# A change to a kernel

A Trainium2 kernel in raw Bass. Each change is traced through the code before it is run; then its result is given, and at the end why.

## The inputs

From the reference program:

~~~python
D_MODEL = 1024
BATCH = 1
SEQ = 256
DEPTH = 2
N_HEADS = 16
HEAD_DIM = D_MODEL // N_HEADS
N_KV_GROUPS = 4
HEADS_PER_GROUP = N_HEADS // N_KV_GROUPS
N_BRANCH = 3
CMP_LEN = 32
CMP_STRIDE = 16
CMP_HIDDEN = 4 * HEAD_DIM
SLC_LEN = 64
SLC_TOP_N = 16
WINDOW = 512
Q_BLOCK = 64
D_FF = 2816
CONV_WIDTH = 3
RMS_EPS = 1e-6
NEG_INF = -1e30
FORCE_SCORE = 1e30
CHUNK = 128
RET_HEADS = 4
RET_QK_DIM = 128
RET_V_DIM = 256
RET_QK_WIDTH = RET_HEADS * RET_QK_DIM
RET_V_WIDTH = RET_HEADS * RET_V_DIM
GMLP_GROUPS = 4
GMLP_WIDTH = D_MODEL
GMLP_GROUP_DIM = GMLP_WIDTH // GMLP_GROUPS
POOL_WINDOWS = (2, 4, 8, 16)
POOL_GROUPS = 4
POOL_WIDTH = D_MODEL
POOL_GROUP_DIM = POOL_WIDTH // POOL_GROUPS
BRANCH_WIDTH = D_MODEL
D_FF_2 = 4 * D_MODEL
N_MOD = 6
ROPE_BASE = 10000.0
EPS = 1e-6
SPLITS = (RET_QK_WIDTH, RET_QK_WIDTH, RET_V_WIDTH, RET_V_WIDTH,
          GMLP_WIDTH, GMLP_WIDTH, POOL_WIDTH, N_BRANCH * D_MODEL)
_drawn_inputs = setup_inputs
def setup_inputs(seed=0):
    out = dict(first_inputs(seed))
    for name, value in second_inputs(seed + 1).items():
        if name != "x":
            out[name + "_2"] = value
    return out
def setup_inputs(seed=0):
    import zlib
    import numpy as np
    out = dict(_drawn_inputs(seed))
    spreads = {}
    factors = {'ada_b': 2.719,
     'kv_norm_g': 2.944,
     'kv_ada_b': 8.0,
     'cmp_pos': 3.071,
     'b_ada_2': 3.435,
     'norm1_2': 8.0,
     'norm2_2': 6.572,
     'bs_gmlp_2': 4.803,
     'vnorm_gmlp_2': 26.484,
     'b_pool_2': 43.888,
     'pool_scale_2': 4.109,
     'final_norm_2': 7.955}
    for name, (base, spread) in spreads.items():
        noise = np.random.default_rng([zlib.crc32(name.encode()), seed]).standard_normal(out[name].shape)
        drawn = base * np.exp(spread * noise) if base else spread * noise
        out[name] = jnp.asarray(drawn.astype(out[name].dtype))
    for name, factor in factors.items():
        out[name] = (out[name] * factor).astype(out[name].dtype)
    return out
~~~

## The kernel

This version passes the check below. Parts that the changes do not touch are left out, as marked.

~~~python
from contextlib import ExitStack
import numpy as np
import concourse.bass as bass
from concourse import mybir
F32 = mybir.dt.float32
F32R = mybir.dt.float32r
I32 = mybir.dt.int32
ALU = mybir.AluOpType
ACT = mybir.ActivationFunctionType
AX = mybir.AxisListType
P = 128
D = 1024
T = 256
KT = D // P
DEPTH = 2
D_FF = 2816
FFN_STEPS = D_FF // 256
# ... lines 18 to 20 left out
R = HEADS // GROUPS
# ... lines 22 to 24 left out
RING = 4
SBUF_TOP = 229344 // 32 * 32
CHUNK = 2048
SLABS = 6
# ... lines 29 to 33 left out
_at = 0
CH = {}
for _name, _n in (("ffn00", 3 * FFN_STEPS), ("conv_in", 12), ("conv_out", 4), ("ffn01", 3 * FFN_STEPS),
# ... lines 37 to 39 left out
                  ("mix1", 48), ("mix1_out", 4), ("ff1", 2 * FF2_STEPS)):
    CH[_name] = _at
    _at += _n
N_CHUNKS = _at
FFN_SEQ = [("in", 0), ("in", 1), ("in", 2)] + [x_ for j in range(FFN_STEPS - 3) for x_ in (("out", j), ("in", j + 3))] + \
# ... lines 45 to 56 stand in the diff
                  ("ff0", FF2_STEPS), ("ff1", FF2_STEPS)):
    HID0[_name] = _at
    _at += _n
VEC = {}
# ... lines 61 to 69 left out
def tables():
    f = np.float32
    ident = np.eye(P, dtype=f)
    ones = np.full((P, P), 1.0 / D, f)
    base = np.concatenate([ident, ones, np.ones((P, 1), f)], 1)
# ... lines 75 to 110 left out
        self.sem, self.key, self.seen, self.n = sem, key, seen, 0
    def __call__(self, ins, mark=None):
# ... lines 113 to 117 left out
def build(nc, I, out, at):
    seen = {}
    ctx = ExitStack()
    with ctx:
        def sb(name, shape, dt=F32):
            return ctx.enter_context(nc.sbuf_tensor(name, shape, dt))
        def sem(name):
            return ctx.enter_context(nc.semaphore(name))
        whi = [sb(f"whi{i}", [P, CHUNK], F32R) for i in range(RING)]
        ring_at = [SBUF_TOP - 4 * CHUNK * (i + 1) for i in range(RING)]
        raw = [nc.alloc_sbuf_tensor_at(f"raw{i}", [P, CHUNK], F32, offset=ring_at[i]) for i in range(RING)]
        wlo = [nc.alloc_sbuf_tensor_at(f"wlo{i}", [P, CHUNK], F32R, offset=ring_at[i]) for i in range(RING)]
        adaw = sb("adaw", [P, 2 * D])
        crow = sb("crow", [P, D])
# ... lines 132 to 134 left out
        oph = {"A": wide[:, :, 0:T], "B": sb("opB_hi", [P, KT, T], F32R)}
        opl = {"A": sb("opA_lo", [P, KT, T], F32R), "B": sb("opB_lo", [P, KT, T], F32R)}
        tmp8 = sb("tmp8", [P, KT, T])
        gact = sb("gact", [P, 2, T])
        hidf = sb("hidf", [P, 2, T])
        base = sb("base", [P, 257])
        ident, onesD, one = base[:, 0:128], base[:, 128:256], base[:, 256:257]
        vec = sb("vecs", [P, N_VEC])
        fresh = sb("fresh", [P, 64])
        mod = sb("mod", [P, 256])
        scl = sb("scl", [P, 11 * 8])
        gat = sb("gat", [P, 10 * 8])
        epsc = sb("epsc", [P, 1])
        epsq = sb("epsq", [P, 1])
        tokn = sb("tokn", [P, 4])
        sd = sb("sd", [P, T])
        rstd = sb("rstd", [P, T])
        rsty = sb("rsty", [P, T])
        accy = sb("accy", [P, 2, T])
        accx = sb("accx", [P, T])
        zt = sb("zt", [P, 4, T])
        zb = sb("zb", [P, 4])
        warm = sb("warm", [P, 1])
        osd = sb("osd", [P, 8])
        MIX = 10240
        mix = sb("mix", [P, MIX])
        PA = ctx.enter_context(nc.psum_tensor("PA", [P, 4, T], F32))
        PB = ctx.enter_context(nc.psum_tensor("PB", [P, 4, T], F32))
        PY = ctx.enter_context(nc.psum_tensor("PY", [P, 8, T], F32))
        PS = {"A": PA, "B": PB, "Y": PY}
        flat = {k: v[:].rearrange("p a b -> p (a b)") for k, v in PS.items()}
        def V(name, i=0, n=KT):
            return vec[:, VEC[name] + i:VEC[name] + i + n]
        raw_ready = [sem(f"raw_ready{i}") for i in range(RING)]
        hi_ready = sem("hi_ready")
        lo_ready = sem("lo_ready")
        multiplied = sem("multiplied")
        ada_ready = [sem(f"ada_ready{i}") for i in range(SLABS)]
        first_ready = [sem(f"first_ready{i}") for i in range(SLABS)]
        ada_used = sem("ada_used")
        crow_in = sem("crow_in")
        crow_again = sem("crow_again")
        act_made = sem("act_made")
# ... lines 178 to 184 stand in the diff
        cmp_in = sem("cmp_in")
        b2_in = sem("b2_in")
        lay_in = sem("lay_in")
        swapped = sem("swapped")
        out_done = sem("out_done")
        steps = {"T": sem("tensor_step"), "S": sem("scalar_step"), "V": sem("vector_step"), "G": sem("gpsimd_step")}
        def need(eng, key, mark):
            eng.wait_ge(steps[key], at[key, mark])
        def area(o, n):
            if o < MIX:
                assert o + n <= MIX, (o, n)
# ... lines 196 to 201 stand in the diff
        UNITS = [(ic, a, r) for a in range(2) for ic in range(2) for r in range(R)]
        def score_at(n_, x_):
            return PA[:, x_, 0:(UNITS[n_][0] + 1) * P]
        def turn_at(n_):
# ... lines 206 to 208 left out
        def head_at(n_):
            b_ = 1 if n_ < 4 else n_ % 2
# ... lines 211 to 256 left out
        slab = [adaw[:, D * i:D * i + D] for i in range(2)] + [area(MIX + 2 * D + D * i, D) for i in range(4)]
        ADA0, RUN, _n = {}, {}, 0
# ... lines 259 to 263 left out
        assert _n == 256 and sum(RUN["ff1"]) == 256
        BLOCKS = [(8 * b, V("ada_b", 8 * b, 8)) for b in range(9)] + [(144 + 8 * b, V("kv_ada_b", 8 * b, 8)) for b in range(2)] + \
            [(72 + 8 * b, V("ada_b", 72 + 8 * b, 8)) for b in range(9)] + [(160 + 8 * b, V("b_ada_2", 8 * b, 8)) for b in range(12)]
        SL = [g % SLABS for g in range(256)]
        BEFORE = [max([h for h in range(g) if SL[h] == SL[g]], default=-1) for g in range(256)]
# ... lines 269 to 274 stand in the diff
        def ada_count(g):
            return sum(1 for h in range(16, g + 1) if SL[h] == SL[g])
        SUB = {}
        for l in range(2):
# ... lines 279 to 291 left out
        def A_(s):
            return scl[:, SUB[s]["i"] * 8:SUB[s]["i"] * 8 + 8]
        def B_(s):
            return mod[:, SUB[s]["shift"]:SUB[s]["shift"] + 8]
# ... lines 296 to 299 left out
        def src_ffn_in(w, j, half):
            return [(wv(w)[:, 4 * half:4 * half + 4, bass.ds(two * D_FF + j, 256)], t * 1024, 4) for t, two in ((0, 0), (1, 1))]
# ... lines 302 to 304 left out
            return [(wv(w)[:, k0 + 4 * q:k0 + 4 * q + 4, bass.ds(c0, 256)], q * 1024, 4) for q in range(2)]
        def src_out(w, row):
            return [(w[bass.ds(row + P * q, P), :], q * 1024, 1) for q in range(2)]
        def src_gates(w):
# ... lines 309 to 314 stand in the diff
            return k * 256 + m * 128
        def tile_out(k, m):
            return k * 1024 + m * 128
        block = ctx.enter_context(nc.Block())
        @block.sync
        def _(sp):
            def chunk(c, src):
                slot = c % RING
                if c >= RING:
                    sp.wait_ge(multiplied, c - (RING - 1))
                for ap, o_, k in src:
                    dst = raw[slot][:, o_:o_ + k * ap.shape[-1]]
                    sp.dma_start(dst if len(ap.shape) == 2 else t3(dst, k), ap).then_inc(raw_ready[slot], 16)
            def first_ada(tiles):
# ... lines 329 to 335 stand in the diff
                    p_ = c0 + FFN_AT[kind, j]
                    if name == "ffn01" and (kind, j) == ("in", 5):
                        sp.wait_ge(multiplied, CH["conv_out"] + 4)
                        sp.dma_start(tnsa, I["t_nsa"]).then_inc(nsa_in, 16)
                        sp.dma_start(pos2, I["cmp_pos2"]).then_inc(cmp_in, 16)
                        w2 = I["cmp_w2"].rearrange("k (m p) d -> k p m d", p=P)
                        for u in range(2):
                            sp.dma_start(w2k[:, :, 64 * u:64 * u + 64], w2[0]).then_inc(cmp_in, 16)
                        sp.dma_start(w2v, w2[1]).then_inc(cmp_in, 16)
                    if name == "ffn11" and (kind, j) == ("in", 4):
                        sp.wait_ge(multiplied, CH["nsa_out"] + 4)
                        sp.dma_start(tb2, I["t_b2"]).then_inc(b2_in, 16)
                        sp.dma_start(posi.bitcast(I32), I["positions"].partition_broadcast(P)).then_inc(b2_in, 16)
# ... lines 349 to 368 stand in the diff
            for k in range(4):
                chunk(CH["conv_out"] + k, src_out(I["a_w_out"], 256 * k))
            ffn("ffn01", I["ffn_w_in"][0, 1], I["ffn_w_out"][0, 1])
            for g in range(3):
# ... lines 373 to 386 left out
            for l in range(2):
                c = CH[f"mix{l}"]
                for g in range(12):
                    for h in range(2):
                        chunk(c + 2 * g + h, src_in512(I["w_in_2"][l], 512 * g, h))
                    if g == 0:
                        sp.wait_ge(ada_used, sum(RUN[("ffn11", "ff0")[l]]))
                    if g == 9:
                        if l == 1:
                            need(sp, "V", "b0.branch_done")
                        sp.dma_start(wT.rearrange("p g t -> p (g t)"), I["ws"][l]).then_inc(lay_in, 16)
                        sp.dma_start(bs, I["bs"][l:l + 1].partition_broadcast(P)).then_inc(lay_in, 16)
                        sp.dma_start(wpool.rearrange("p (g k n) -> p g k n", g=4, k=2).rearrange("p g k n -> p (g k) n"),
                                     I["w_pool"][l].rearrange("(g p) n -> p g n", p=P)).then_inc(lay_in, 16)
# ... lines 401 to 418 left out
        def _(pe):
            S = Steps(steps["T"], "T", seen)
            freed = {}
            def take(buf):
                if buf in freed:
                    s, v = freed.pop(buf)
                    pe.wait_ge(s, v)
            def by(buf, key, mark):
                freed[buf] = (steps[key], at[key, mark])
            def mm3(o_, c_slot, woff, X2, rhs, start, stop):
                xh, xl = X2
                w1, w2_ = whi[c_slot][:, woff:woff + P], wlo[c_slot][:, woff:woff + P]
                nc.tensor.matmul(o_, w1, rhs(xh), start=start, stop=False, skip_group_check=True)
                nc.tensor.matmul(o_, w1, rhs(xl), start=False, stop=False, skip_group_check=True)
                return nc.tensor.matmul(o_, w2_, rhs(xh), start=False, stop=stop, skip_group_check=True)
            def chunk(c, slot, ps, tile, kts, ms, op, k_first, k_last, before=None, tag=None):
                pe.wait_ge(lo_ready, c + 1)
                for kk, k in enumerate(kts):
                    if before:
                        before(k)
                    for m in range(ms):
                        last = mm3(ps[:, m, :], slot, tile(kk, m), (oph[op], opl[op]),
                                   lambda t_, k=k: t_[:, k, :], k == k_first and m % 2 == 0, k == k_last)
                        if tag and k == k_last and m in (1, 3, 5):
                            S(last, f"{tag}.bank{m // 2}")
                last.then_inc(multiplied, 1)
# ... lines 445 to 465 left out
                        last = nc.tensor.matmul(o_[:, 0:T], whi[slot][:, w_], opl["A"][:, k, :], start=False, stop=k == KT - 1,
                                                skip_group_check=True)
# ... lines 468 to 479 left out
                        last = nc.tensor.matmul(flat["A"][:, 512 * h + 260:512 * h + 260 + P], onesD, accx[:, P * h:P * h + P],
                                                start=True, stop=True, skip_group_check=True)
                    S(last, f"{sub}.ssq")
                return products
            def out_rows(c, kts, op, k0, first, final, tag=None):
                pe.wait_ge(lo_ready, c + 1)
                slot = c % RING
                for a_, b_ in [(kk, m) for kk in range(2) for m in range(KT)] if tag is None else \
                        [(kk, 2 * q + m) for q in range(4) for kk in range(2) for m in range(2)]:
                    last = mm3(PY[:, b_, :], slot, tile_out(a_, b_), (oph[op], opl[op]), lambda t_, k=k0 + a_: t_[:, k, :],
                               first and a_ == 0 and b_ % 2 == 0, final and a_ == 1)
                    if tag and a_ == 1 and b_ in (1, 3, 5):
                        S(last, f"{tag}.y{b_ // 2}")
                last.then_inc(multiplied, 1)
# ... lines 494 to 499 left out
            def idle(n):
                for _ in range(n):
                    nc.tensor.matmul(flat["A"][:, 0:P], ident, onesD, start=True, stop=True)
# ... lines 503 to 525 left out
                            chunk(p_ + h, (p_ + h) % RING, PS[buf], tile_ffn_in, range(4 * h, 4 * h + 4), 4, "A", 0, 7,
                                  lo_of(tag) if j == (2 if z else 0) else None)
                        freed[buf] = (hid_made, h0 + j + 1)
            def ff2(l, tag):
                c0 = CH[f"ff{l}"]
                h0 = HID0[f"ff{l}"]
                for kind, j in FF2_SEQ:
# ... lines 533 to 541 left out
                        zchunk(p_, zbanks("AB" if j < 2 else "Y")[2 * (j % 2):2 * (j % 2) + 2], tile_in256, range(8), tag,
                               xnorm(tag) if j == 1 else None, j == 3)
                        if j != 2:
                            by("ABYY"[j], "V", f"{tag}.z{j}")
                    else:
                        buf = "AB"[j % 2]
                        take(buf)
                        chunk(p_, p_ % RING, PS[buf], tile_in256, range(8), 2, "A", 0, 7, lo_of(tag) if j == 4 else None)
                        freed[buf] = (act_made, h0 + j + 1)
            def boundary(sub, nsub):
                take("A")
                if not sub.startswith("b"):
                    take("B")
                    need(pe, "V", f"{sub}.acc")
                    for i in range(3):
                        if i == 1:
                            need(pe, "S", f"{sub}.ysq3")
                        sq = tmp8[:, 5 + i, :] if i else accy[:, 0, :]
# ... lines 560 to 570 left out
                elif nsub == "fin":
                    take("B")
                    need(pe, "V", "fin.acc")
                    for k in range(3, KT):
                        if k > 3:
                            need(pe, "S", f"fin.sq{k}")
                        sq = tmp8[:, k, :] if k > 3 else accx
                        for h in range(2):
                            last = nc.tensor.matmul(PB[:, 2, h:h + 1], sq[:, P * h:P * h + P], one, start=k == 3 and h == 0,
                                                    stop=k == KT - 1, skip_group_check=True)
                    S(last, "fin.ssq")
                    need(pe, "V", "fin.diag")
# ... lines 583 to 595 stand in the diff
                for g, bufs in enumerate(("AB", "Y")):
                    for n_ in bufs:
                        take(n_)
                    zgroup(c + 2 * g, bufs, tile_in512, sub, xnorm(sub) if g == 1 else None)
# ... lines 600 to 602 left out
            for g in range(2, 6):
                buf = "AB"[g % 2]
# ... lines 605 to 615 left out
            for kv in range(2):
                buf = "BA"[kv]
# ... lines 618 to 629 left out
            for kv in range(2):
                need(pe, "V", f"blo{kv}")
                for h in range(2):
                    c = CH["cmp"] + 2 * kv + h
                    pe.wait_ge(lo_ready, c + 1)
                    for k in range(8):
                        for m in range(2):
                            last = mm3(PA[:, 2 * kv + m, 0:60], c % RING, tile_in256(k, m), (bh, bl),
                                       lambda t_, kk=8 * h + k, kv=kv: t_[:, (kv * 16 + kk) * 60:(kv * 16 + kk) * 60 + 60],
# ... lines 639 to 646 left out
                        last = nc.tensor.transpose(flat["Y"][:, (n_ * 4 + jc * 2 + a) * P:(n_ * 4 + jc * 2 + a + 1) * P],
                                                   vtmp[br][:, a, jc * P:jc * P + P], ident)
# ... lines 649 to 667 left out
            zgroup(c, "AB", tile_in512, "11")
# ... lines 669 to 724 left out
                zchunk(c + 4, zbanks("Y"), tile_in512, range(k, k + 1), "11", at_=k - 4, done=k == KT - 1)
# ... lines 726 to 728 left out
                    last = mm3(PY[:, m, :], (co + k // 2) % RING, tile_out(k % 2, m), (oph["B"], opl["B"]), lambda t_: t_[:, k, :],
                               k == 0 and m % 2 == 0, k == KT - 1)
                return last
            def first_piece(k):
                zchunk(c + 3, zbanks("Y"), tile_in512, range(k, k + 1), "11", at_=k, done=k == 3)
# ... lines 734 to 739 left out
                last = nc.tensor.transpose(flat["B"][:, ic * 48:ic * 48 + 48], gfm[0:48, ic * P:ic * P + P], ident[0:48, 0:48])
# ... lines 741 to 760 left out
                last = nc.tensor.transpose(flat["B"][0:64, 512 + r * P:512 + r * P + P],
                                           pc32[:, 0, 4 * r:4 * r + 2, :].rearrange("p h n -> p (h n)"), ident)
# ... lines 763 to 788 left out
                        last = nc.tensor.transpose(flat["Y"][0:64, 1024 + r * P:1024 + r * P + P],
                                                   pc32[:, 1, 4 * r:4 * r + 2, :].rearrange("p h n -> p (h n)"), ident)
# ... lines 791 to 799 left out
                            last = nc.tensor.transpose(flat["Y"][:, 1024 + (ic * 4 + r) * P:1024 + (ic * 4 + r + 1) * P],
                                                       pc32[:, ic, 4 * r:4 * r + 4, :].rearrange("p h n -> p (h n)"), ident)
# ... lines 802 to 936 left out
        def _(act):
            S = Steps(steps["S"], "S", seen)
            nxt = [0]
            AC = nc.scalar.activation
# ... lines 941 to 946 left out
            def prep_to(c):
                while nxt[0] < min(c, N_CHUNKS):
                    prep(nxt[0], 384 if nxt[0] == CH["nsa_in"] + 2 else CHUNK)
                    nxt[0] += 1
# ... lines 951 to 960 left out
            def load_table(func):
                act.wait_ge(steps["S"], S.n)
                S(AC(warm[:], epsc[:], func))
# ... lines 964 to 1015 left out
            def ffn(name, tag, z):
# ... lines 1017 to 1020 left out
                def high(j):
                    act.wait_ge(hid_made, h0 + j + 1)
                    if j >= 2:
                        act.wait_ge(multiplied, c0 + FFN_AT["out", j - 2] + 1)
                    b_ = 2 * (j % 2)
                    AC(oph["B"][:, b_:b_ + 2, :], hidf[:], ACT.Copy).then_inc(hid_hi, 1)
                for kind, j in FFN_SEQ:
# ... lines 1028 to 1051 left out
                    else:
# ... lines 1053 to 1055 left out
                        AC(gact[:], PS["AB"[j % 2]][:, 0:2, :], ACT.Silu).then_inc(act_made, 1)
                        prep_to(p_ + 5)
                    high(j)
            def ff2(l, tag):
                c0 = CH[f"ff{l}"]
                h0 = HID0[f"ff{l}"]
                def high(j):
                    act.wait_ge(act_made, h0 + j + 1)
                    if j >= 4:
                        act.wait_ge(multiplied, c0 + FF2_AT["out", j - 4] + 1)
                    b_ = 2 * (j % 4)
                    AC(oph["B"][:, b_:b_ + 2, :], gact[:], ACT.Square).then_inc(hid_hi, 1)
                    act.wait_ge(hid_lo, h0 + j)
                    AC(hidf[:], gact[:], ACT.Square).then_inc(hid_made, 1)
                for kind, j in FF2_SEQ:
# ... lines 1071 to 1085 left out
                    act.wait_ge(hid_made, h0 + j)
                    act.wait_ge(hid_hi, h0 + j)
                    if j < 4:
                        for m in range(2):
                            i_ = AC(gact[:, m, :], zt[:, 2 * (j % 2) + m, :], ACT.Relu, bias=zb[:, 2 * (j % 2) + m:2 * (j % 2) + m + 1])
                        i_.then_inc(act_made, 1)
                    else:
                        AC(gact[:], PS["AB"[j % 2]][:, 0:2, :], ACT.Relu).then_inc(act_made, 1)
                    high(j)
# ... lines 1095 to 1116 stand in the diff
            xroot("01")
            prep_to(c + 5)
            for g in range(2):
                zcopy(f"conv{g}", [cb_[:, 4 * g + m, :] for m in range(4)])
# ... lines 1121 to 1293 left out
        def _(dve):
            S = Steps(steps["V"], "V", seen)
            nxt = [0]
            TT, STT, TS = nc.vector.tensor_tensor, nc.vector.scalar_tensor_tensor, nc.vector.tensor_scalar
            def own(v):
                dve.wait_ge(steps["V"], v)
            def settle():
                dve.wait_ge(steps["V"], S.n)
            def split(slot, w=CHUNK):
                TT(wlo[slot][:, 0:w], raw[slot][:, 0:w], whi[slot][:, 0:w].bitcast(F32), ALU.subtract).then_inc(lo_ready, 1)
            def prep_to(c):
                while nxt[0] < min(c, N_CHUNKS):
                    dve.wait_ge(hi_ready, nxt[0] + 1)
                    split(nxt[0] % RING, 384 if nxt[0] == CH["nsa_in"] + 2 else CHUNK)
                    nxt[0] += 1
            ran = [0]
# ... lines 1310 to 1321 stand in the diff
                dve.wait_ge(ada_used, g0 + n)
                for b in range(g0 // 8, (g0 + n) // 8):
                    m0, bias = BLOCKS[b]
                    v = S(TT(mod[:, m0:m0 + 8], fresh[:, 8 * (b % 8):8 * (b % 8) + 8], bias, ALU.add))
                own(v)
                for s_ in SCALES[name]:
                    sh = SUB[s_]["shift"]
                    v = S(STT(A_(s_), mod[:, sh + 8:sh + 16], 1.0, SUB[s_]["g_pre"], ALU.add, ALU.mult), f"{name}.mod")
                for s_ in GATES[name]:
                    sh = SUB[s_]["shift"]
                    if SUB[s_]["g_post"] is not None:
                        v = S(STT(G_(s_), mod[:, sh + 16:sh + 24], SUB[s_]["w"], SUB[s_]["g_post"], ALU.mult, ALU.mult),
                              f"{s_}.gate")
                    else:
                        v = S(TS(G_(s_), mod[:, sh + 16:sh + 24], 1.0, None, ALU.mult))
                own(v)
# ... lines 1338 to 1341 left out
            def pre(sub, src, after=None):
                def low(k):
                    need(dve, "S", f"{sub}.hi{k}")
                    S(STT(opl["A"][:, k, :], src[:, k, :], B_(sub)[:, k:k + 1], oph["A"][:, k, :].bitcast(F32),
                          ALU.add, ALU.subtract), f"{sub}.lo{k}")
# ... lines 1347 to 1366 left out
            def widened(nsub):
                own(S(nc.vector.tensor_copy(wide[:, :, T:T + 1], B_(nsub).unsqueeze(2))))
                S(TT(wide[:, :, T + 1:ZC], B_(nsub).unsqueeze(2), wide[:, :, T:T + 1].bitcast(F32), ALU.subtract), f"{nsub}.wide")
# ... lines 1370 to 1374 left out
                def low(k):
                    need(dve, "S", f"{nsub}.zhi{k}")
                    S(STT(opl["A"][:, k, :], x[:, k, :], A_(nsub)[:, k:k + 1], oph["A"][:, k, :].bitcast(F32),
                          ALU.mult, ALU.subtract), f"{nsub}.zlo{k}")
# ... lines 1379 to 1431 left out
                def some(p_):
                    ada_to(r0 + ffn_due(name, p_ - c0))
                def low(j):
                    dve.wait_ge(hid_hi, h0 + j + 1)
                    b_ = 2 * (j % 2)
                    TT(opl["B"][:, b_:b_ + 2, :], hidf[:], oph["B"][:, b_:b_ + 2, :].bitcast(F32), ALU.subtract).then_inc(hid_lo, 1)
# ... lines 1438 to 1507 left out
            def ff2(l, tag):
# ... lines 1509 to 1511 left out
                def some(p_):
                    ada_to(r0 + ff2_due(f"ff{l}", p_ - c0))
                def zev(j):
                    dve.wait_ge(multiplied, c0 + j + 1)
                    if j >= 2:
                        dve.wait_ge(act_made, h0 + j - 1)
                    ps = flat["ABYY"[j]][:, 1024 * (j == 3):1024 * (j == 3) + 1024].rearrange("p (m e) -> p m e", e=512)
                    b_ = 2 * (j % 2)
                    S(TT(zt[:, b_:b_ + 2, :], ps[:, :, 0:T], rstd[:].unsqueeze(1).broadcast_to([P, 2, T]), ALU.mult))
                    S(nc.vector.tensor_reduce(zb[:, b_:b_ + 2], ps[:, :, T:ZC], AX.X, ALU.add), f"{tag}.z{j}")
                def hid(j):
                    dve.wait_ge(hid_made, h0 + j + 1)
                    b_ = 2 * (j % 4)
                    TT(opl["B"][:, b_:b_ + 2, :], hidf[:], oph["B"][:, b_:b_ + 2, :].bitcast(F32), ALU.subtract).then_inc(hid_lo, 1)
# ... lines 1526 to 1539 left out
                for kind, j in FF2_SEQ[4:]:
                    p_ = c0 + FF2_AT[kind, j]
                    if kind == "out":
# ... lines 1543 to 1545 left out
                            some(p_)
                        elif j == FF2_STEPS - 2:
                            ada_to(r0 + rn)
                            mods(f"ff{l}")
                        continue
# ... lines 1551 to 1572 stand in the diff
            inverse("01")
            zevac("conv0", "AB")
            prep_to(c + 5)
            pre("01", tmp8, c + 6)
            need(dve, "S", "conv0")
# ... lines 1578 to 1892 left out
        def _(pool):
            S = Steps(steps["G"], "G", seen)
            def acc_x(nsub):
                for k in range(1, KT):
                    need(pool, "S", f"{nsub}.sq{k}")
                    if k > 1:
                        pool.wait_ge(steps["G"], S.n)
                    S(pool.tensor_tensor(accx[:], tmp8[:, 0, :] if k == 1 else accx[:], tmp8[:, k, :], ALU.add), f"{nsub}.acc")
            sent = [16]
            def ada_send(n):
                while sent[0] < n:
                    g = sent[0]
# ... lines 1905 to 1910 stand in the diff
            def ada_with(name, due, last):
                c0, r0 = CH[name], RUN[name][0]
                for p in range(last + 1):
                    if r0 + due(name, p) > sent[0]:
                        pool.wait_ge(multiplied, c0 + max(1, p - 3))
# ... lines 1916 to 1923 stand in the diff
                ada_send(RUN["conv"][0] + 2 * i + 2)
            acc_x("02")
            ada_ffn("ffn01")
            S(pool.memset(vcmp, 0.0), "vpad")
# ... lines 1928 to 1934 left out
            pool.wait_ge(ada_used, ADA0["ffn11"][0])
            pool.dma_start(crow[:], I["c_rows"][1:2].partition_broadcast(P)).then_inc(crow_again, 16)
# ... lines 1937 to 1967 left out
    adat = np.concatenate([w[l, :, v].T.reshape(KT, P, D) for w, l, vs in (
        (ada, 0, range(9)), (kva, 0, range(2)), (ada, 1, range(9)), (ad2, 0, range(6)), (ad2, 1, range(6)))
        for v in vs])
# ... lines 1971 to 1992 left out
        ins = {n: nc.dram_tensor(n, v.shape, mybir.dt.from_np(v.dtype), kind="ExternalInput").ap() for n, v in dram.items()}
# ... lines 1994 to 2004 left out
~~~

## The check

Each version is built for the chip and then run in the instruction-level simulator with its race detector on. The run must end, and the outputs must be finite and agree with the reference within bounds. A version can fail by a data race, a semaphore race, a deadlock, NaN or inf, wrong values, a read of memory that it has not written, or a refusal by the build. The simulator fills memory that was never written with NaN and refuses most reads of bytes that still belong to an earlier tile.

## Change 1, to the kernel above

~~~diff
--- before.py
+++ after.py
@@ -45,12 +45,17 @@
     [("out", j) for j in range(FFN_STEPS - 3, FFN_STEPS)]
 FF2_SEQ = [("in", j) for j in range(5)] + [x_ for j in range(FF2_STEPS - 5) for x_ in (("out", j), ("in", j + 5))] + \
     [("out", j) for j in range(FF2_STEPS - 5, FF2_STEPS)]
-FFN_AT, FF2_AT = {}, {}
-for _seq, _places, _in in ((FFN_SEQ, FFN_AT, 2), (FF2_SEQ, FF2_AT, 1)):
+HEAD = 4
+FIRST_SEQ = [("head", 0), ("in", HEAD), ("in", HEAD + 1)] + \
+    [x_ for j in range(FFN_STEPS - HEAD - 2) for x_ in (("out", j), ("in", j + HEAD + 2))] + \
+    [("out", j) for j in range(FFN_STEPS - HEAD - 2, FFN_STEPS)]
+FFN_AT, FF2_AT, FIRST_AT = {}, {}, {}
+for _seq, _places, _in in ((FFN_SEQ, FFN_AT, 2), (FF2_SEQ, FF2_AT, 1), (FIRST_SEQ, FIRST_AT, 2)):
     _at = 0
     for _x in _seq:
         _places[_x] = _at
-        _at += _in if _x[0] == "in" else 1
+        _at += {"in": _in, "out": 1, "head": KT}[_x[0]]
+FIRST_TILES = [t_ for k in range(KT) for t_ in (KT + k, k)]
 HID0 = {}
 _at = 0
 for _name, _n in (("ffn00", FFN_STEPS), ("ffn01", FFN_STEPS), ("ffn10", FFN_STEPS), ("ffn11", FFN_STEPS),
@@ -178,7 +183,7 @@
         hid_made = sem("hid_made")
         hid_hi = sem("hid_hi")
         hid_lo = sem("hid_lo")
-        x_in = sem("x_in")
+        x_in = [sem(f"x_in{i}") for i in range(2)]
         vec_in = sem("vec_in")
         base_in = sem("base_in")
         nsa_in = sem("nsa_in")
@@ -196,6 +201,9 @@
                 return mix[:, o:o + n]
             assert o - MIX + n <= 6 * D
             return scr[:, o - MIX:o - MIX + n]
+        crow1, unit = area(0, D)[0:1], area(D, P)[0:1]
+        def head_ps(j):
+            return (PA[:], PB[:], PY[:, 0:4, :], PY[:, 4:8, :])[j]
         zspare = flat["A"].rearrange("p (h e) -> p h e", h=2)[:, :, 260:260 + P]
         def zbanks(bufs):
             return [flat[n_][:, 512 * i:512 * i + 512] for n_ in bufs for i in range(2 if n_ != "Y" else 4)]
@@ -269,6 +277,8 @@
         def ffn_due(name, p):
             rn, a_ = RUN[name][1], 3 if name == "ffn10" else 5
             return min(rn, max(0, p - a_ + 1) * rn // (FFN_AT["in", FFN_STEPS - 1] - a_))
+        def first_due(p):
+            return min(RUN["ffn00"][1], max(0, p - KT + 1) * RUN["ffn00"][1] // (FIRST_AT["out", FFN_STEPS - 3] - KT))
         def ff2_due(name, p):
             rn = RUN[name][1]
             return min(rn, max(0, p - 5) * rn // (FF2_AT["out", FF2_STEPS - 4] - 6))
@@ -309,6 +319,8 @@
             return [(wv(w)[:, 4 * q:4 * q + 4, D:D + 48], q * 192, 4) for q in range(2)]
         def tile_ffn_in(k, m):
             return (m // 2) * 1024 + k * 256 + (m % 2) * 128
+        def tile_head(j, m):
+            return j * 512 + (m // 2) * 256 + (m % 2) * 128
         def tile_in512(k, m):
             return k * 512 + m * 128
         def tile_in256(k, m):
@@ -329,7 +341,28 @@
                 for f in tiles:
                     if f >= SLABS:
                         sp.wait_ge(ada_used, f - SLABS + 1)
-                    sp.dma_start(slab[f % SLABS], I["adat"][f]).then_inc(first_ready[f % SLABS], 16)
+                    sp.dma_start(slab[f % SLABS], I["adat"][FIRST_TILES[f]]).then_inc(first_ready[f % SLABS], 16)
+            def head(k, w):
+                slot = k % RING
+                if k >= RING:
+                    sp.wait_ge(multiplied, k - (RING - 1))
+                for two in range(2):
+                    sp.dma_start(raw[slot][:].rearrange("p (j t c) -> p t j c", j=HEAD, t=2)[:, two],
+                                 w[P * k:P * k + P, two * D_FF:two * D_FF + 256 * HEAD].rearrange("p (j c) -> p j c", j=HEAD)) \
+                        .then_inc(raw_ready[slot], 16)
+            def ffn_first(w_in, w_out):
+                first_ada(range(0, 4))
+                for k in range(KT):
+                    head(k, w_in)
+                    if k + 2 < KT:
+                        first_ada(range(2 * k + 4, 2 * k + 6))
+                for kind, j in FIRST_SEQ[1:]:
+                    p_ = FIRST_AT[kind, j]
+                    if kind == "in":
+                        for h in range(2):
+                            chunk(p_ + h, src_ffn_in(w_in, j * 256, h))
+                    else:
+                        chunk(p_, src_out(w_out, j * 256))
             def ffn(name, w_in, w_out):
                 c0 = CH[name]
                 for kind, j in FFN_SEQ:
@@ -349,20 +382,17 @@
                     if kind == "in":
                         for h in range(2):
                             chunk(p_ + h, src_ffn_in(w_in, j * 256, h))
-                            if p_ + h == 0:
-                                first_ada(range(6, 16))
                     else:
                         chunk(p_, src_out(w_out, j * 256))
             def ff2(l, w_in, w_out):
                 for kind, j in FF2_SEQ:
                     chunk(CH[f"ff{l}"] + FF2_AT[kind, j], src_in256(w_in, j * 256) if kind == "in" else src_out(w_out, j * 256))
-            sp.dma_start(crow[:], I["c_rows"][0:1].partition_broadcast(P)).then_inc(crow_in, 16)
-            first_ada(range(0, 2))
+            sp.dma_start(crow1, I["c_rows"][0:1]).then_inc(crow_in, 16)
+            sp.dma_start(base[:], I["t_base"]).then_inc(base_in, 16)
+            for i in range(2):
+                sp.dma_start(x[:, 4 * i:4 * i + 4, :], I["x_fm"][:, 4 * i:4 * i + 4, :]).then_inc(x_in[i], 16)
             sp.dma_start(vec[:], I["vec"]).then_inc(vec_in, 16)
-            sp.dma_start(base[:], I["t_base"]).then_inc(base_in, 16)
-            first_ada(range(2, 6))
-            sp.dma_start(x[:], I["x_fm"]).then_inc(x_in, 16)
-            ffn("ffn00", I["ffn_w_in"][0, 0], I["ffn_w_out"][0, 0])
+            ffn_first(I["ffn_w_in"][0, 0], I["ffn_w_out"][0, 0])
             for n_, g in enumerate(CONV_ORDER):
                 for h in range(2):
                     chunk(CH["conv_in"] + 2 * n_ + h, src_in512(I["a_w_in"], 512 * g, h))
@@ -583,13 +613,59 @@
                     nc.tensor.matmul(PB[:, 0, 0:P], onesD, sd[:, 0:P], start=True, stop=True, skip_group_check=True)
                     need(pe, "S", "fin.diag")
                     S(nc.tensor.matmul(PB[:, 0, P:T], onesD, sd[:, P:T], start=False, stop=True, skip_group_check=True), "fin.root")
-            pe.wait_ge(base_in, 16)
-            for f in range(8, 17):
-                pe.wait_ge(ada_used, f)
+            def ffn_first():
+                need(pe, "G", "unit")
+                pe.wait_ge(crow_in, 16)
+                for h in range(2):
+                    last = nc.tensor.matmul(flat["A"][:, 512 * h:512 * h + 512], unit, crow1[:, 512 * h:512 * h + 512], start=True,
+                                            stop=True)
+                S(last, "crow")
+                pe.wait_ge(base_in, 16)
+                need(pe, "S", "csil0")
+                idle(8)
+                need(pe, "V", "in.acc")
+                for h in range(2):
+                    last = nc.tensor.matmul(PB[:, 2, h:h + 1], accx[:, P * h:P * h + P], one, start=h == 0, stop=True,
+                                            skip_group_check=True)
+                S(last, "in.xssq")
                 idle(6)
-            need(pe, "V", "first.mod")
-            idle(8)
-            ffn("ffn00", "00", True)
+                need(pe, "V", "in.diag")
+                nc.tensor.matmul(PB[:, 0, 0:P], onesD, sd[:, 0:P], start=True, stop=True, skip_group_check=True)
+                need(pe, "S", "in.diag")
+                S(nc.tensor.matmul(PB[:, 0, P:T], onesD, sd[:, P:T], start=False, stop=True, skip_group_check=True), "in.root")
+                for f in range(1, 4):
+                    idle(9)
+                    pe.wait_ge(ada_used, f)
+                need(pe, "S", "in.rstd")
+                for k in range(KT):
+                    for j in range(HEAD):
+                        if j == HEAD - 1:
+                            pe.wait_ge(lo_ready, k + 1)
+                        else:
+                            need(pe, "V", f"00.piece{k}.{j}")
+                        if j == 0:
+                            need(pe, "V", f"00.lo{k}")
+                        for m in range(4):
+                            last = mm3(head_ps(j)[:, m, :], k % RING, tile_head(j, m), (oph["A"], opl["A"]),
+                                       lambda t_, k=k: t_[:, k, :], k == 0 and m % 2 == 0, k == KT - 1)
+                        if k == KT - 1 and j < HEAD - 1:
+                            S(last, f"00.head{j}")
+                    last.then_inc(multiplied, 1)
+                freed["A"], freed["B"], freed["Y"] = (hid_made, 1), (hid_made, 2), (hid_made, 4)
+                for kind, j in FIRST_SEQ[1:]:
+                    p_ = FIRST_AT[kind, j]
+                    if kind == "out":
+                        pe.wait_ge(hid_lo, j + 1)
+                        if j == 0:
+                            take("Y")
+                        out_rows(p_, (0, 1), "B", 2 * (j % 4), j == 0, j == FFN_STEPS - 1, "00" if j == FFN_STEPS - 1 else None)
+                    else:
+                        buf = "AB"[j % 2]
+                        take(buf)
+                        for h in range(2):
+                            chunk(p_ + h, (p_ + h) % RING, PS[buf], tile_ffn_in, range(4 * h, 4 * h + 4), 4, "A", 0, 7)
+                        freed[buf] = (hid_made, j + 1)
+            ffn_first()
             by("Y", "V", "00.u7")
             boundary("00", "01")
             def zpair(c, sub, names):
@@ -1095,22 +1171,82 @@
                     if j == 2:
                         pre(tag, tmp8, lambda k: need(act, "T", f"{tag}.zhalf") if k < 4 else act.wait_ge(multiplied, c0 + 4))
                         prep_to(c0 + 6)
+            def ffn_first():
+                S(AC(warm[:], epsc[:], ACT.Silu))
+                need(act, "T", "crow")
+                S(AC(crow[:], flat["A"], ACT.Silu), "csil0")
+                load_table(ACT.Sqrt)
+                for i in range(2):
+                    act.wait_ge(x_in[i], 16)
+                    S(AC(tmp8[:, 4 * i:4 * i + 4, :], x[:, 4 * i:4 * i + 4, :], ACT.Square), f"in.sq{i}")
+                need(act, "T", "in.xssq")
+                S(AC(tokn[:, 0:2], PB[:, 2, 0:2], ACT.Sqrt, bias=epsq[:], scale=1.0 / D ** 3), "in.xsd")
+                act.wait_ge(base_in, 16)
+                need(act, "V", "in.recip")
+                S(AC(sd[:, P:T], ident, ACT.Copy, scale=tokn[:, 3:4]), "in.diag")
+                need(act, "T", "in.root")
+                S(AC(rstd[:], PB[:, 0, :], ACT.Copy), "in.rstd")
+                act.wait_ge(vec_in, 16)
+                need(act, "V", "in.gb")
+                def high_x(k):
+                    act.wait_ge(ada_used, 2 * k + 1)
+                    v = S(AC(A_("00")[:, k:k + 1], fresh[:, KT + k:KT + k + 1], ACT.Identity, scale=V("norm_g", k, 1),
+                             bias=osd[:, k:k + 1]))
+                    act.wait_ge(ada_used, 2 * k + 2)
+                    S(AC(B_("00")[:, k:k + 1], fresh[:, k:k + 1], ACT.Identity, bias=V("ada_b", k, 1)))
+                    need(act, "G", f"00.xn{k}")
+                    if k >= 4:
+                        need(act, "V", f"00.lo{k - 4}")
+                    act.wait_ge(steps["S"], v)
+                    v = S(AC(zt[:, k % 4, :], tmp8[:, k, :], ACT.Copy, scale=A_("00")[:, k:k + 1]))
+                    act.wait_ge(steps["S"], v)
+                    S(AC(oph["A"][:, k, :], zt[:, k % 4, :], ACT.Identity, bias=B_("00")[:, k:k + 1]), f"00.hi{k}")
+                def high(j):
+                    act.wait_ge(hid_made, j + 1)
+                    if j >= 4:
+                        act.wait_ge(multiplied, FIRST_AT["out", j - 4] + 1)
+                    b_ = 2 * (j % 4)
+                    AC(oph["B"][:, b_:b_ + 2, :], hidf[:], ACT.Copy).then_inc(hid_hi, 1)
+                high_x(0)
+                for k in range(KT):
+                    slot = k % RING
+                    act.wait_ge(raw_ready[slot], 32 * (k // RING + 1))
+                    if k >= RING:
+                        act.wait_ge(multiplied, k - (RING - 1))
+                    for j in range(HEAD):
+                        ins = AC(whi[slot][:, 512 * j:512 * j + 512], raw[slot][:, 512 * j:512 * j + 512], ACT.Copy)
+                        if j < HEAD - 1:
+                            S(ins, f"00.piece{k}.{j}")
+                        else:
+                            ins.then_inc(hi_ready, 1)
+                    if k + 1 < KT:
+                        high_x(k + 1)
+                nxt[0] = KT
+                load_table(ACT.Silu)
+                for j in range(HEAD):
+                    prep_to(KT + 1 + min(j, 2))
+                    if j < HEAD - 1:
+                        need(act, "T", f"00.head{j}")
+                    else:
+                        act.wait_ge(multiplied, KT)
+                    if j:
+                        act.wait_ge(hid_made, j)
+                    AC(gact[:], head_ps(j)[:, 0:2, :], ACT.Silu).then_inc(act_made, 1)
+                    high(j)
+                for kind, j in FIRST_SEQ[1:]:
+                    p_ = FIRST_AT[kind, j]
+                    if kind == "out":
+                        if p_ + 4 <= 33 + 1:
+                            prep_to(p_ + 4)
+                        continue
+                    prep_to(p_ + 4)
+                    act.wait_ge(multiplied, p_ + 2)
+                    act.wait_ge(hid_made, j)
+                    AC(gact[:], PS["AB"[j % 2]][:, 0:2, :], ACT.Silu).then_inc(act_made, 1)
+                    prep_to(p_ + 5)
+                    high(j)
             need(act, "G", "consts")
-            S(AC(warm[:], epsc[:], ACT.Silu))
-            act.wait_ge(crow_in, 16)
-            S(AC(crow[:], crow[:], ACT.Silu), "csil0")
-            load_table(ACT.Sqrt)
-            prep_to(1)
-            act.wait_ge(x_in, 16)
-            need(act, "V", "first.mod")
-            for k in range(KT):
-                S(AC(oph["A"][:, k, :], x[:, k, :], ACT.Copy, scale=A_("00")[:, k:k + 1]), f"00.zhi{k}")
-                if k == 3:
-                    prep_to(2)
-            for k in range(KT):
-                S(AC(tmp8[:, k, :], x[:, k, :], ACT.Square), f"00.sq{k}")
-            prep_to(3)
-            ffn("ffn00", "00", True)
+            ffn_first()
             boundary("00", "01", CH["conv_in"], CH["conv_in"])
             c = CH["conv_in"]
             prep_to(c + 4)
@@ -1310,12 +1446,14 @@
             def ada_to(n):
                 while ran[0] < n:
                     g = ran[0]
+                    col = g % 64
                     if g < 16:
                         dve.wait_ge(first_ready[g % SLABS], 16 * (g // SLABS + 1))
+                        col = FIRST_TILES[g]
                     else:
                         dve.wait_ge(ada_ready[SL[g]], 16 * ada_count(g))
                     nc.vector.tensor_tensor_reduce(slab[SL[g]], slab[SL[g]], crow[:], 1.0, 0.0, ALU.mult, ALU.add,
-                                                   accum_out=fresh[:, g % 64:g % 64 + 1]).then_inc(ada_used, 1)
+                                                   accum_out=fresh[:, col:col + 1]).then_inc(ada_used, 1)
                     ran[0] += 1
             def mods(name):
                 g0, n = ADA0[name]
@@ -1551,22 +1689,74 @@
                     prep_to(p_ + 4)
                     some(p_)
                     hid(j)
-            need(dve, "S", "csil0")
-            for f in range(16):
-                if f == 12:
-                    prep_to(1)
-                ada_to(f + 1)
-            dve.wait_ge(vec_in, 16)
-            mods("first")
-            widened("00")
-            dve.wait_ge(x_in, 16)
-            for k in range(KT):
-                need(dve, "S", f"00.zhi{k}")
-                S(STT(opl["A"][:, k, :], x[:, k, :], A_("00")[:, k:k + 1], oph["A"][:, k, :].bitcast(F32), ALU.mult, ALU.subtract),
-                  f"00.zlo{k}")
-                if k == 3:
-                    prep_to(2)
-            ffn("ffn00", "00", True)
+            def ffn_first():
+                need(dve, "S", "in.sq0")
+                S(TT(accy[:], tmp8[:, 0:2, :], tmp8[:, 2:4, :], ALU.add))
+                need(dve, "S", "in.sq1")
+                v = S(TT(tmp8[:, 4:6, :], tmp8[:, 4:6, :], tmp8[:, 6:8, :], ALU.add))
+                own(v)
+                own(S(TT(accy[:], accy[:], tmp8[:, 4:6, :], ALU.add)))
+                S(TT(accx[:], accy[:, 0, :], accy[:, 1, :], ALU.add), "in.acc")
+                dve.wait_ge(vec_in, 16)
+                S(STT(osd[:], V("ada_b", 8), 1.0, V("norm_g"), ALU.add, ALU.mult), "in.gb")
+                dve.wait_ge(base_in, 16)
+                need(dve, "S", "in.xsd")
+                own(S(nc.vector.reciprocal(tokn[:, 2:4], tokn[:, 0:2]), "in.recip"))
+                S(TS(sd[:, 0:P], ident, tokn[:, 2:3], None, ALU.mult), "in.diag")
+                need(dve, "S", "csil0")
+                ada_to(4)
+                for k in range(KT):
+                    slot = k % RING
+                    for j in range(HEAD):
+                        if j < HEAD - 1:
+                            need(dve, "S", f"00.piece{k}.{j}")
+                        else:
+                            dve.wait_ge(hi_ready, k + 1)
+                        sl_ = slice(512 * j, 512 * j + 512)
+                        ins = TT(wlo[slot][:, sl_], raw[slot][:, sl_], whi[slot][:, sl_].bitcast(F32), ALU.subtract)
+                        if j < HEAD - 1:
+                            S(ins, f"00.piece{k}.{j}")
+                        else:
+                            ins.then_inc(lo_ready, 1)
+                        if j == 0:
+                            need(dve, "S", f"00.hi{k}")
+                            S(STT(opl["A"][:, k, :], zt[:, k % 4, :], B_("00")[:, k:k + 1], oph["A"][:, k, :].bitcast(F32),
+                                  ALU.add, ALU.subtract), f"00.lo{k}")
+                    ada_to(min(16, 2 * k + 6))
+                nxt[0] = KT
+                def low(j):
+                    dve.wait_ge(hid_hi, j + 1)
+                    b_ = 2 * (j % 4)
+                    TT(opl["B"][:, b_:b_ + 2, :], hidf[:], oph["B"][:, b_:b_ + 2, :].bitcast(F32), ALU.subtract).then_inc(hid_lo, 1)
+                def some(p_):
+                    ada_to(RUN["ffn00"][0] + first_due(p_))
+                for j in range(HEAD):
+                    prep_to(KT + 1 + min(j, 2))
+                    dve.wait_ge(act_made, j + 1)
+                    if j:
+                        dve.wait_ge(hid_lo, j)
+                    TT(hidf[:], gact[:], head_ps(j)[:, 2:4, :], ALU.mult).then_inc(hid_made, 1)
+                    low(j)
+                for kind, j in FIRST_SEQ[1:]:
+                    p_ = FIRST_AT[kind, j]
+                    if kind == "out":
+                        if p_ + 4 <= 33 + 1:
+                            prep_to(p_ + 4)
+                        if j < FFN_STEPS - 3:
+                            some(p_)
+                        elif j == FFN_STEPS - 3:
+                            ada_to(sum(RUN["ffn00"]))
+                            mods("ffn00")
+                        continue
+                    prep_to(p_ + 4)
+                    some(p_)
+                    dve.wait_ge(act_made, j + 1)
+                    dve.wait_ge(hid_lo, j)
+                    TT(hidf[:], gact[:], PS["AB"[j % 2]][:, 2:4, :], ALU.mult).then_inc(hid_made, 1)
+                    prep_to(p_ + 5)
+                    some(p_ + 1)
+                    low(j)
+            ffn_first()
             boundary("00", "01", CH["conv_in"], CH["conv_in"])
             c = CH["conv_in"]
             prep_to(c + 4)
@@ -1905,6 +2095,7 @@
                     pool.wait_ge(ada_used, BEFORE[g] + 1)
                     pool.dma_start(slab[SL[g]], I["adat"][g]).then_inc(ada_ready[SL[g]], 16)
                     sent[0] += 1
+            S(pool.memset(unit, 1.0), "unit")
             S(pool.memset(epsq[:], EPS / D ** 2))
             S(pool.memset(epsc[:], EPS), "consts")
             S(pool.memset(cv_[:, :, 0:2], 0.0), "cpad")
@@ -1916,8 +2107,13 @@
                         ada_send(r0 + due(name, p))
             def ada_ffn(name):
                 ada_with(name, ffn_due, FFN_AT["in", FFN_STEPS - 1])
-            acc_x("00")
-            ada_ffn("ffn00")
+            need(pool, "S", "in.rstd")
+            for k in range(KT):
+                S(pool.tensor_tensor(tmp8[:, k, :], x[:, k, :], rstd[:], ALU.mult), f"00.xn{k}")
+            for p in range(KT, FIRST_AT["out", FFN_STEPS - 3] + 1):
+                if RUN["ffn00"][0] + first_due(p) > sent[0]:
+                    pool.wait_ge(multiplied, p - 3)
+                    ada_send(RUN["ffn00"][0] + first_due(p))
             acc_x("01")
             for i in range(4):
                 pool.wait_ge(multiplied, CH["conv_in"] + (3, 4, 5, 8)[i])
~~~

### Trace

1. Hunks in order.
- Tables: adds `HEAD = 4`, `FIRST_SEQ`, `FIRST_AT`, `FIRST_TILES`.
- Semaphores: `x_in` becomes a list of two.
- Areas: `crow1` (mix columns 0–1023, partition 0), `unit` (mix 1024–1151, partition 0), `head_ps` (PA, PB, the halves of PY).
- `first_due`, `tile_head`: new indices.
- Sync queue: tiles permuted by `FIRST_TILES`; `head` and `ffn_first` added; the opening DMAs reordered.
- PE, ACT, DVE: a new `ffn_first` each, replacing the `first.mod` and `zhi`/`zlo` path.
- DVE `ada_to`: column `col` permuted for g < 16.
- Pool: `unit` memset, `00.xn{k}` into `tmp8`, and a sending loop over `first_due`.

2. Chunk numbering. `FIRST_AT` by hand: head 0, in4 8, in5 10, out0 12, in6 13, out1 15, in7 16, out2 18, in8 19, out3 21, in9 22, out4 24, in10 25, then out5 27 to out10 32. The total is 8 + 7·2 + 11 = 33 = `3 * FFN_STEPS`, so later chunk numbers stay put.

3. The modulation row. The pool memsets `unit` and increments "unit"; PE waits for that and for `crow_in`, then multiplies K=1 into 512-column pieces of PA, one bank each. ACT waits for "crow" and writes `crow` with "csil0"; DVE waits for "csil0" before `ada_to(4)`. Does another writer touch mix 0–1151 early? The pool's `cv_[:, :, 0:2]` memset is next to it, and the place of `cv_` is left out, so that overlap cannot be settled. The constants are safe: `need(act, "G", "consts")` stands before the call `ffn_first()`, and the epsq memset precedes that mark.

4. The norm. ACT squares halves after `x_in[i]`. DVE adds with `own` between dependent adds, ending in `in.acc`. PE writes `PB[:, 2, h]` (PB's second bank), ACT takes the root, DVE the reciprocal. With 1/D³ and EPS/D² the reciprocal is D/rms, and `onesD` brings it to 1/rms. The first matmul into `PB[:, 0, 0:P]` starts the group, so `PB[:, 0, P:T]` with `start=False` finds clear bits and overwrites, as the Trainium skill's PSUM page describes. Head writes to PB come after `need(pe, "S", "in.rstd")`, which closes the reuse of that bank.

5. Head weights. The DMA view "p (j t c) -> p t j c" puts gate or up at j·512 + t·256 + c, and `tile_head(j, m)` reads j·512 + (m//2)·256 + (m%2)·128: equal. For k=0 both DMAs raise `raw_ready[0]` to 32; for k=4 the queue waits for `multiplied` 1, and ACT waits for 64 and for `multiplied` 1 before it rewrites `whi[0]`. For k=7 the wait is `multiplied` 4. PSUM groups: m=0 and m=2 start at k=0, one per bank, across eight separate banks.

6. Ada tiles inside the head. DVE has run 4 tiles before k=0 and min(16, 2k+6) after trip k. ACT `high_x(k)` waits for `ada_used` 2k+2: at k=1 that is 4, already there; at k=7 it is 16, present after DVE trip 5. The Sync queue sends tiles 10 and 11 after `ada_used` 5 and 6 (DVE trip 0), before head 4; tiles 14 and 15 need 9 and 10 (trip 2) and come before head 6. No cycle. `zt[:, k % 4]` is rewritten only after `00.lo{k-4}`.

7. Hidden steps 0–3. ACT and DVE call `prep_to` 9, 10, 11, 11. Chunk 10 needs `multiplied` 7, which head trip 6 gives without ACT's later work. ACT applies Silu after `00.head{j}`, DVE makes `hidf`, ACT `high(j)` copies to `oph["B"]` pair j%4, DVE subtracts. This reaches `hid_made` 4 and `hid_lo` 4. PE then holds A free at 1, B free at 2, Y free at 4.

8. Step in4, p_=8. ACT: `prep_to(12)`, Silu, `prep_to(13)`, then `high(4)`. There: `act.wait_ge(multiplied, FIRST_AT["out", j - 4] + 1)` = 12+1 = 13. Question: can PE reach 13 with only chunks 0–12 prepared? PE runs in4 (8, 9), in5 (10, 11), out0 (12); out0 needs `hid_lo` 1, `hid_made` 4 and `lo_ready` 13. DVE also calls `prep_to(13)` before its `low(4)`, so `lo_ready` gets to 13. Its `some(8)` and `some(9)` wait on pool sends gated at `multiplied` 5 and 6. This trip goes through.

9. Step in5, p_=10. ACT: `prep_to(14)`, waits `multiplied` 12, `hid_made` 5, does Silu, `prep_to(15)`, which prepares chunks up to 14, then `high(5)`. Its wait is `FIRST_AT["out", 1] + 1` = 15+1 = 16. Question: who prepares chunk 15? PE after out0 runs in6 (chunks 13, 14; buffer A free at `hid_made` 5) and `multiplied` becomes 15. Then out1: `out_rows(15, ...)` begins with `pe.wait_ge(lo_ready, 16)`. That needs DVE's split of chunk 15, which waits for `hi_ready` 16, raised only by ACT's prep of chunk 15.

10. ACT's next prep is at out0, `prep_to(p_ + 4)` = `prep_to(16)`, but that trip follows `high(5)` in ACT's program. ACT's queue is strict FIFO, so nothing after the wait can run. The circle: ACT in `high(5)` waits for `multiplied` 16; PE at out1 waits for `lo_ready` 16; DVE can give only 15 before ACT prepares chunk 15. DVE meanwhile has made `hid_made` 6, called its own `prep_to(15)`, and stops at `low(5)` on `hid_hi` 6. No other engine increments `multiplied`, `hi_ready` or `lo_ready` in the printed code.

11. Does an unseen line prepare chunk 15 earlier? The body of `prep` (lines 941–946) is left out, but `prep_to` is printed and calls it once per chunk below its argument, and 15 is excluded by `prep_to(15)`. The old `ffn` gave more room: at in3 (p_=7) its wait was out1 = 9, +1 = 10, against `prep_to(12)` by the same p_+5 form. The new order runs inputs further ahead of the outputs, while four pairs of `oph["B"]` make `high(j)` depend on out j−4. in6 has the same shape: it asks for `multiplied` 19 after `prep_to(18)`.

12. Remaining places. `ada_to` sends tile g to `FIRST_TILES[g]`, so `fresh` 8–15 feed the scale and 0–7 the shift, as `high_x` reads them. Pool `00.xn{k}` writes `tmp8` after "in.rstd", which follows every earlier reader of `tmp8`.

13. Weighing. The circle of steps 9–10 rests on fixed numbers (15 prepared against 16 awaited) and is met on every schedule. The possible overlap of `crow1` with `cv_` depends on unseen lines and ranks below it. The forecast is a hang in the first feed-forward block at hidden step 5.

Verdict before the run: it deadlocks (chance of passing: 4 in 100).

### Result

The version deadlocked.

~~~text
DeadlockException: Deadlock detected!
simulate(): machine quiescent with 50 timeline(s) still parked — deadlock:
  core 0 I-145: parked on SemWait { wait: SyncWait { sync_type: semaphore, id: 106, ant_name: Some("multiplied"), wait_mode: sem_ge_imm, wait_value: Some(16), wait_reg: None }, receive_overhead_ns: 0 }
  core 0 I-18972: parked on SemWait { wait: SyncWait { sync_type: semaphore, id: 106, ant_name: Some("multiplied"), wait_mode: sem_ge_imm, wait_value: Some(16), wait_reg: None }, receive_overhead_ns: 8 }
  core 0 I-1953: parked on SemWait { wait: SyncWait { sync_type: semaphore, id: 105, ant_name: Some("lo_ready"), wait_mode: sem_ge_imm, wait_value: Some(16), wait_reg: None }, receive_overhead_ns: 29 }
~~~

## Trying a fix

Steps 9 and 10 found it. `lo_ready` 16 is PE's wait at out1; one `multiplied` 16 is ACT's `high(5)`, the other likely Sync's load of chunk 19 or Pool's send. Three of 50 waits are shown. ACT and DVE must both prepare chunk `p_ + 5` before `high(j)` and `low(j)`.

~~~diff
--- before.py
+++ after.py
@@ -1244,5 +1244,5 @@
                     act.wait_ge(hid_made, j)
                     AC(gact[:], PS["AB"[j % 2]][:, 0:2, :], ACT.Silu).then_inc(act_made, 1)
-                    prep_to(p_ + 5)
+                    prep_to(p_ + 6)
                     high(j)
             need(act, "G", "consts")
@@ -1754,5 +1754,5 @@
                     dve.wait_ge(hid_lo, j)
                     TT(hidf[:], gact[:], PS["AB"[j % 2]][:, 2:4, :], ALU.mult).then_inc(hid_made, 1)
-                    prep_to(p_ + 5)
+                    prep_to(p_ + 6)
                     some(p_ + 1)
                     low(j)
~~~

For in5 to in9 `high(j)` waits for `multiplied` `p_ + 6`, which now equals the prepared count. Chunk `p_ + 5` needs its slot freed at `multiplied` `p_ + 2`, which ACT has already awaited, so no new circle forms; in10 stops at chunk 30. DVE splits the same chunk before `low(j)`. What remains is a fault hidden behind the deadlock, in the handover to `boundary` or in left-out users of the first modulation values. Chance of passing: 85 in 100.

The patched version passed the check.

The run confirms that the deadlock is gone and the values agree; the patched version was not run on a chip. The patch cures the fault and keeps the new order. `high(j)` and `low(j)` now stand behind one more prepared chunk. Neither hunk was tested alone. The "must" holds for in5 to in9; in4 waits for 13 and in10 for 29, which `prep_to(p_ + 5)` covered. Pool as a waiter is a guess at left-out `RUN`. For in5 to in9, deferring both calls past the next "out" trip's `prep_to` could also serve (not run). It would not do for in4: in5 follows it with no "out" between, and DVE there waits for `hid_lo` 5, which `low(4)` must have raised.

## Why change 1 failed

An engine must not wait, directly or through another engine, for a chunk that it prepares only later in its own order. ACT waited directly for `multiplied`, and DVE waited through `hid_hi`. The rule comes from the code. Before the change, `FFN_SEQ` put out j-2, which `high(j)` awaited, two chunks after in j, so the wait was for p + 3 against p + 5 prepared.

A chip would hang as well (not run): the waits are real semaphore waits, and the Trainium skill's ScalarE queue is strict FIFO.

The trace in hindsight. The verdict before the run was right, and steps 9 and 10 decided it. Step 3 left a doubt on left-out lines, whether `cv_` overlaps `crow1`; the patched version keeps both lines and passed, so the check found no fault there. The in6 gap of step 11 is real but was not reached, since in5 stops first; the patched version closes it too, with `prep_to(19)` against a wait of 19.

To carry over. When a chunk order is changed so inputs run further ahead of outputs, compare, for each step, the output chunk that a buffer-reuse wait requires with the last chunk already prepared at that point by each engine that prepares chunks and stands behind that wait.
